# A change to a kernel

A Trainium2 kernel in Tile for eight cores. Each change is traced through the code before it is run; then its result is given, and at the end why.

## The inputs

From the reference program:

~~~python
D_MODEL = 1024
BATCH = 1
SEQ = 1024
DEPTH = 1
NSA_HEADS = 8
NSA_KV_GROUPS = 2
NSA_HEAD_DIM = 64
NSA_REP = NSA_HEADS // NSA_KV_GROUPS
NSA_BRANCHES = 3
CMP_STRIDE = 16
CMP_BLOCK = 2 * CMP_STRIDE
CMP_HIDDEN = 2 * NSA_HEAD_DIM
SLC_BLOCK = 64
SLC_TOPK = 8
WINDOW = 512
Q_BLOCK = 128
RET_HEADS = 4
RET_HEAD_DIM = 128
RET_CHUNK = 128
N_BRANCH = 2
BRANCH_WIDTH = NSA_HEADS * NSA_HEAD_DIM
D_FF = -(-8 * D_MODEL // (3 * 256)) * 256
EPS = 1e-6
NEG_INF = -1e9
FORCE_BONUS = 1e4
Q_W = NSA_HEADS * NSA_HEAD_DIM
KV_W = NSA_BRANCHES * 2 * NSA_KV_GROUPS * NSA_HEAD_DIM
NSA_GATE_W = NSA_HEADS * NSA_BRANCHES
RET_W = 4 * RET_HEADS * RET_HEAD_DIM
MERGE_W = N_BRANCH * D_MODEL
N_IN = Q_W + KV_W + NSA_GATE_W + RET_W + MERGE_W
kernel_name = 'hybrid_nsa_retention_block'
_drawn_inputs = setup_float32
def setup_float32(seed: int = 0) -> dict:
    key = jax.random.key(0)
    ks = jax.random.split(key, 16)
    f32 = jnp.float32
    def nrm(k, shape, scale):
        return jax.random.normal(k, shape, f32) * scale
    def gain(k, shape):
        return 1.0 + 0.01 * jax.random.normal(k, shape, f32)
    L, dh = DEPTH, NSA_HEAD_DIM
    return {
        'x': jax.random.normal(ks[0], (BATCH, SEQ, D_MODEL), f32),
        'norm1_g': gain(ks[1], (L, D_MODEL)),
        'w_in': nrm(ks[2], (L, D_MODEL, N_IN), D_MODEL ** -0.5),
        'nsa_q_norm': gain(ks[3], (L, dh)),
        'nsa_k_norm': gain(ks[4], (L, NSA_BRANCHES, dh)),
        'cmp_pe': nrm(ks[5], (L, 2, CMP_BLOCK, dh), 0.1),
        'cmp_w1': nrm(ks[6], (L, 2, CMP_BLOCK, dh, CMP_HIDDEN), (CMP_BLOCK * dh) ** -0.5),
        'cmp_w2': nrm(ks[7], (L, 2, CMP_HIDDEN, dh), CMP_HIDDEN ** -0.5),
        'ret_gn_g': gain(ks[8], (L, RET_HEADS, RET_HEAD_DIM)),
        'w_branch': nrm(ks[9], (L, N_BRANCH, BRANCH_WIDTH, D_MODEL), BRANCH_WIDTH ** -0.5),
        'w_out': nrm(ks[10], (L, D_MODEL, D_MODEL), D_MODEL ** -0.5),
        'norm2_g': gain(ks[11], (L, D_MODEL)),
        'ffn_w_gate': nrm(ks[12], (L, D_MODEL, D_FF), D_MODEL ** -0.5),
        'ffn_w_up': nrm(ks[13], (L, D_MODEL, D_FF), D_MODEL ** -0.5),
        'ffn_w_down': nrm(ks[14], (L, D_FF, D_MODEL), D_FF ** -0.5),
    }
def setup_float32(seed=0):
    import zlib
    import numpy as np
    out = dict(_drawn_inputs(seed))
    spreads = {}
    factors = {'norm1_g': 6.837,
     'nsa_q_norm': 8.0,
     'nsa_k_norm': 8.0,
     'cmp_pe': 3.299,
     'ret_gn_g': 8.0,
     'norm2_g': 8.0}
    for name, (base, spread) in spreads.items():
        noise = np.random.default_rng([zlib.crc32(name.encode()), seed]).standard_normal(out[name].shape)
        drawn = base * np.exp(spread * noise) if base else spread * noise
        out[name] = jnp.asarray(drawn.astype(out[name].dtype))
    for name, factor in factors.items():
        out[name] = (out[name] * factor).astype(out[name].dtype)
    return out
def setup_inputs():
    return {k: jnp.asarray(v).astype(jnp.bfloat16) for k, v in setup_float32(0).items()}
~~~

## The kernel

This version passes the check below.

~~~python
import numpy as np
import ml_dtypes
import concourse.bass as bass
from concourse import mybir
BF = mybir.dt.bfloat16
F32 = mybir.dt.float32
AF = mybir.ActivationFunctionType
OP = mybir.AluOpType
AX = mybir.AxisListType
NEG = -1e9
EPS = 1e-6
def input_shard_spec():
    return {"x": (None, ("core_a", "core_b", "hbm"), None)}
def _tables():
    bf = ml_dtypes.bfloat16
    p = np.arange(128)
    h2, i = p // 64, p % 64
    cf, cb, qa = [], [], []
    for pid in range(8):
        g, j, r = pid // 4, pid % 4, pid // 2
        gam = 1.0 - 2.0 ** (-5.0 - r)
        F = [np.stack([np.full(128, gam ** 128.0), (h2 == 0) * 1.0, (h2 == 1) * 1.0], 1)]
        B = []
        s = np.arange(4)
        n = np.arange(63)
        t = 256 * s[None, :] + 64 * j + i[:, None]
        ok = ((16 * n[None, None, :] + 31) <= t[:, :, None]).reshape(128, 252)
        B.append(np.where(ok, 0.0, NEG))
        jb = np.arange(16)[None, None, :]
        cur = (4 * s + j)[None, :, None]
        forced = (jb == 0) | (jb == cur) | (jb == cur - 1)
        bon = np.where(jb > cur, NEG, np.where(forced, 1e4, 0.0))
        F.append(np.broadcast_to(bon, (128, 4, 16)).reshape(128, 64))
        rel = p[None, :] - p[:, None]
        F.append(np.where(rel >= 0, gam ** np.maximum(rel, 0.0), 0.0))
        F.append(ok.reshape(128, 4, 63).any(2) * 1.0)
        F.append((i[:, None] == i[None, :]) * 1.0)
        cf.append(np.concatenate(F, 1))
        kk = np.arange(256)
        q = 64 * j + i
        diag = np.where(kk[None, :] <= q[:, None], 0.0, NEG)
        lo = np.where(kk[None, :] > q[:, None], 0.0, NEG)
        B += [diag, lo]
        for m in (diag, lo):
            mt = m.T.reshape(2, 128, 128)
            B.append(mt.transpose(1, 0, 2)[:, :, 0:64].reshape(128, 128))
        B.append(np.broadcast_to(gam ** (p + 1.0), (128, 128)))
        A = np.zeros((128, 4, 2, 32))
        for hp in range(2):
            A[:, :, hp, 0] = A[:, :, hp, 1] = (2.0 ** -(4.0 * g + 2 * h2 + hp + 1))[:, None]
        B.append(A[:, 0].reshape(128, 64))
        cb.append(np.concatenate(B, 1))
        qa.append(A.transpose(3, 1, 2, 0).reshape(32, 1024))
    k = np.arange(1024)
    ka = np.zeros((32, 1088))
    ka[0, :1024], ka[1, :1024], ka[2, :1024] = 128 * (k // 128), k % 128, 1.0
    ka[3 + k // 64, k] = 1.0
    ce = 16 * np.arange(64) + 31
    ka[0, 1024:], ka[1, 1024:] = 128 * (ce // 128), ce % 128
    ov = np.zeros((128, 16))
    cs = 16 * np.arange(63)
    ss = 64 * np.arange(16)
    ov[:63] = (cs[:, None] <= ss[None, :] + 63) & (cs[:, None] + 31 >= ss[None, :])
    gr = 1.0 - 2.0 ** (-5.0 - np.arange(4))
    kd = gr[None, :] ** (127.0 - p[:, None])
    cp = np.concatenate([np.eye(128), ov], 1)
    return (np.stack(cf).astype(np.float32), np.stack(cb).astype(bf), np.stack(qa).astype(bf), ka.astype(bf), cp.astype(bf), kd.astype(np.float32))
def kernel(tc, ins, outs):
    from contextlib import ExitStack
    nc = tc.nc
    V, S, G, T = nc.vector, nc.scalar, nc.gpsimd, nc.tensor
    pid = nc.partition_id()
    j = pid % 4
    ds = bass.ds
    cf_np, cb_np, qa_np, ka_np, cp_np, kd_np = _tables()
    cfd = nc.inline_tensor(cf_np, name="cfd")
    cbd = nc.inline_tensor(cb_np, name="cbd")
    qad = nc.inline_tensor(qa_np, name="qad")
    kad = nc.inline_tensor(ka_np, name="kad")
    cpd = nc.inline_tensor(cp_np, name="cpd")
    kdd = nc.inline_tensor(kd_np, name="kdd")
    NP = cp_np.shape[1]
    NF, NB = cf_np.shape[2], cb_np.shape[2]
    groups = [list(range(8))]
    win = ins["w_in"][0].rearrange("(k p) n -> p k n", p=128)
    es = ExitStack()
    with es:
        cst = es.enter_context(tc.sbuf_pool(name="cst", bufs=1, side="left"))
        per = es.enter_context(tc.sbuf_pool(name="per", bufs=1, side="right", reuse_waits="tile"))
        ps = es.enter_context(tc.psum_pool(name="ps", bufs=1))
        S.preload_act_table_set("natural_log_exp_and_others")
        ld = nc.sync.dma_start
        stream = []
        Sync = mybir.DependencyInfo(mybir.DependencyClass.Sync, mybir.DependencyReason.DATA)
        gate = []
        def sdma(out, in_):
            ins_ = ld(out=out, in_=in_)
            if gate:
                tc.add_manual_dep(ins_.ins, gate.pop().ins.name, Sync, reason="send first")
            if len(stream) >= 4:
                tc.add_manual_dep(ins_.ins, stream[-4].ins.name, Sync, reason="pace")
            stream.append(ins_)
        def wdma(out, in_):
            m = min(4, out.shape[1])
            n = out.shape[1] // m
            for h in range(m):
                sdma(out[:, h * n:(h + 1) * n], in_[:, h * n:(h + 1) * n])
        rings = [(per, "w8", 9)]
        def w8(shape):
            p_, tag, n = rings[-1]
            return p_.tile(shape, BF, name=tag, tag=tag, bufs=n)
        def bank(tag="S"):
            return ps.tile([128, 512], F32, name=tag, tag=tag, bufs=2)
        def bankb(tag="tr"):
            return ps.tile([128, 1024], BF, name=tag, tag=tag, bufs=1)
        def bank1(tag="acc"):
            return ps.tile([128, 512], F32, name=tag, tag=tag, bufs=1)
        rab = cst.tile([128, 8, 32], F32, name="rab")
        rq = cst.tile([128, 8, 256], BF, name="rq")
        KT = [cst.tile([96, 1024], BF, name=f"KT{b}") for b in range(2)]
        vaug = cst.tile([128, 8, 194], BF, name="vaug")
        rret = cst.tile([128, 8, 512], BF, name="rret")
        rr = cst.tile([128, 8, 128], BF, name="rr")
        ry = cst.tile([128, 8, 128], BF, name="ry")
        KTr = [KT[b][0:64, :].rearrange("p (r f) -> p r f", r=8) for b in range(2)]
        es2 = ExitStack()
        cc = es2.enter_context(tc.collective(replica_groups=groups, shared_outs=[rab[:], rq[:], KTr[0], KTr[1], vaug[:], rret[:], rr[:], ry[:]], sems=7))
        a2a = "R p S f -> S p R f"
        x_t = cst.tile([128, 1024], BF, name="x_t")
        sdma(x_t[:], ins["x"][0])
        attp = tc.sbuf_pool(name="att", bufs=1, side="left")
        at_ = attp.__enter__()
        early = tc.sbuf_pool(name="early", bufs=1, side="right")
        ep = early.__enter__()
        g1B = ep.tile([128, 1024], BF, name="g1B")
        sdma(g1B[:], ins["norm1_g"][0].partition_broadcast(128))
        cbp = cst.tile([128, NP], BF, name="cbp")
        ld(out=cbp[:], in_=cpd[:, :])
        def wcols(c0, n):
            t_ = w8([128, 8, n])
            if n > 256:
                wdma(t_[:], win[:, :, c0:c0 + n])
            else:
                for h in range(2):
                    sdma(t_[:, 4 * h:4 * h + 4], win[:, 4 * h:4 * h + 4, c0:c0 + n])
            return t_
        gq = cst.tile([64, 4], BF, name="gq")
        ld(out=gq[:, 0:1], in_=ins["nsa_q_norm"][0].rearrange("(d o) -> d o", o=1))
        ld(out=gq[:, 1:4], in_=ins["nsa_k_norm"][0].rearrange("b d -> d b"))
        wc = wcols(512, 256)
        pe = ep.tile([32, 2, 64], BF, name="pe")
        ld(out=pe[:], in_=ins["cmp_pe"][0].rearrange("v l d -> l v d"))
        wq = wcols(0, 512)
        w1 = w8([128, 32, 128])
        for kv in range(2):
            for lh in range(4):
                sdma(w1[kv * 64:(kv + 1) * 64, lh * 8:(lh + 1) * 8], ins["cmp_w1"][0, kv].rearrange("l d f -> d l f")[:, lh * 8:(lh + 1) * 8])
        wkv = wcols(768, 512)
        wzg = ep.tile([128, 8, 24], BF, name="wzg")
        ld(out=wzg[:], in_=win[:, :, 1280:1304])
        QT = [at_.tile([96, 4, 2, 2, 64], BF, name=f"QT{b}") for b in range(2)]
        KC = at_.tile([96, 64], BF, name="KC")
        for b in (1, 0):
            ld(out=KT[b][64:96, :], in_=kad[:, 0:1024])
        ld(out=KC[64:96, :], in_=kad[:, 1024:1088])
        ld(out=QT[1][64:96].rearrange("p a b c d -> p (a b c d)"), in_=qad[ds(pid, 1), :, :].rearrange("o p c -> p (o c)"))
        cb = at_.tile([128, NB], BF, name="cb")
        sdma(cb[:], cbd[ds(pid, 1), :, :].rearrange("o p c -> p (o c)"))
        w2 = at_.tile([128, 2, 64], BF, name="w2")
        ld(out=w2[:], in_=ins["cmp_w2"][0].rearrange("v f d -> f v d"))
        kdec = cst.tile([128, 4], F32, name="kdec")
        ld(out=kdec[:], in_=kdd[:, :])
        cf = at_.tile([128, NF], F32, name="cf")
        ld(out=cf[:], in_=cfd[ds(pid, 1), :, :].rearrange("o p c -> p (o c)"))
        gn = cst.tile([128, 4], BF, name="gn")
        ld(out=gn[:], in_=ins["ret_gn_g"][0].rearrange("r e -> e r"))
        gC, hm0, hm1 = (cf[:, c:c + 1] for c in range(3))
        bonus = cf[:, 3:67].rearrange("p (s j) -> p s j", s=4)
        DT = cf[:, 67:195]
        cmask = cb[:, 0:252].rearrange("p (s n) -> p s n", s=4)
        mrow = [cb[:, 252:508], cb[:, 508:764]]
        mT = [cb[:, 764 + m * 128:892 + m * 128].rearrange("p (k i) -> p k i", k=2) for m in range(2)]
        qdB = cb[:, 1020:1148]
        Ainit = cb[:, 1148:1212]
        rowok = cf[:, 195:199]
        fold = cf[:, 199:327]
        ident = cbp[:, 0:128]
        one = cst.tile([128, 1], F32, name="one")
        V.memset(one[:], 1.0)
        eps = cst.tile([128, 1], F32, name="eps")
        V.memset(eps[:], EPS)
        oned = cst.tile([128, 128], BF, name="oned")
        V.memset(oned[:], 1.0 / 128)
        qm = ep.tile([128, 8, 256], BF, name="qm")
        vmt = ep.tile([128, 8, 194], BF, name="vm")
        vm = vmt[:, :, 0:130].rearrange("p s (b d) -> p s b d", b=2)
        G.memset(vmt[:], 1.0)
        rm = ep.tile([128, 8, 4, 128], BF, name="rm")
        G.memset(rm[:, :, 2:4, :], 0.0)
        def rs_(t_):
            S.activation(t_, t_, AF.Ln, bias=eps[0:t_.shape[0], :])
            S.activation(t_, t_, AF.Exp, scale=-0.5)
        es.enter_context(tc.manual_schedule(engines={mybir.EngineType.PE, mybir.EngineType.Activation, mybir.EngineType.DVE, mybir.EngineType.Pool}))
        ss = cst.tile([128, 1], F32, name="ss")
        h = ep.tile([128, 1024], BF, name="h")
        S.activation(h[:], x_t[:], AF.Square, scale=1.0 / 32, accum_out=ss[:])
        rs_(ss[:])
        hT = cst.tile([128, 8, 128], BF, name="hT")
        tp = bankb()
        for n in range(2):
            hs = slice(n * 512, (n + 1) * 512)
            V.scalar_tensor_tensor(h[:, hs], x_t[:, hs], ss[:], g1B[:, hs], OP.mult, OP.mult)
        for k in range(8):
            T.transpose(tp[:, k * 128:(k + 1) * 128], h[:, k * 128:(k + 1) * 128], ident)
        for n in range(2):
            V.tensor_copy(hT[:, n * 4:n * 4 + 4].rearrange("p a b -> p (a b)"), tp[:, n * 512:(n + 1) * 512])
        def rowproj(w, n, tag="Z"):
            pt = bank(tag)
            for k in range(8):
                T.matmul(pt[:, 0:n], lhsT=hT[:, k], rhs=w[:, k, 0:n], start=(k == 0), stop=(k == 7))
            return pt
        def colproj(pt, w, c):
            for k in range(8):
                T.matmul(pt[:, c * 128:(c + 1) * 128], lhsT=w[:, k, c * 128:(c + 1) * 128], rhs=hT[:, k], start=(k == 0), stop=(k == 7))
        kg = cst.tile([64, 3], F32, name="kg")
        V.tensor_scalar(kg[:], gq[:, 1:4], 0.125, None, OP.mult)
        V.tensor_tensor(kg[:], kg[:], gq[:, 0:1].to_broadcast([64, 3]), OP.mult)
        wr = [wcols(1304, 512)]
        cs_ = {}
        def cmp1a():
            hid0 = at_.tile([128, 4, 64], F32, name="hid0")
            G.tensor_copy(hid0[:].rearrange("p a (r c) -> p a r c", r=8), rab[:].rearrange("p r (a c) -> p a r c", a=4))
            hid = at_.tile([128, 2, 63], F32, name="hid")
            hv = hid0[:].rearrange("p (v a) n -> p v a n", a=2)
            G.tensor_tensor(hid[:], hv[:, :, 0, 0:63], hv[:, :, 1, 1:64], OP.add)
            ge = at_.tile([128, 2, 63], F32, name="ge")
            G.tensor_tensor(ge[:], hid[:], hid[:], OP.mult)
            G.tensor_scalar(ge[:], ge[:], 0.044715, 1.0, OP.mult, OP.add)
            G.tensor_tensor(ge[:], ge[:], hid[:], OP.mult)
            G.tensor_scalar(ge[:], ge[:], -2.0 * 0.7978845608028654, 43.0, OP.mult, OP.min)
            cs_["hid"], cs_["ge"] = hid, ge
        def cmp1b():
            ge = cs_["ge"]
            S.activation(ge[:], ge[:], AF.Exp)
            S.activation(ge[:], ge[:], AF.Ln, bias=one[:])
            S.activation(ge[:], ge[:], AF.Exp, scale=-1.0)
        def cmp1c():
            hg = at_.tile([128, 2, 63], BF, name="hg")
            V.tensor_tensor(hg[:], cs_["hid"][:], cs_["ge"][:], OP.mult)
            pc = bank1()
            for kv in range(2):
                T.matmul(pc[0:63, kv * 64:(kv + 1) * 64], lhsT=hg[:, kv, :], rhs=w2[:, kv, :], start=True, stop=True)
            cs_["pc"] = pc
        pc_ = bank("Z")
        for gg in range(2):
            for kv in range(2):
                for k in range(8):
                    T.matmul(pc_[kv * 64:(kv + 1) * 64, gg * 128:(gg + 1) * 128], lhsT=wc[:, k, kv * 128 + gg * 64:kv * 128 + gg * 64 + 64], rhs=hT[:, k], start=(k == 0), stop=(k == 7))
        tpe = bankb()
        for kv in range(2):
            T.transpose(tpe[kv * 64:(kv + 1) * 64, 0:32], pe[:, kv, :], ident[0:32, 0:32])
        peT = ep.tile([128, 32], F32, name="peT")
        V.tensor_copy(peT[:], tpe[:, 0:32])
        kvp = ep.tile([128, 2, 16, 16], BF, name="kvp")
        for part in range(2):
            V.tensor_tensor(kvp[:, part], pc_[:, 0:256].rearrange("p (c l) -> p c l", l=16), peT[:, part * 16:(part + 1) * 16].unsqueeze(1).to_broadcast([128, 16, 16]), OP.add)
        pq = rowproj(wq, 512)
        qsq = ep.tile([128, 8, 64], F32, name="qsq")
        pqv = pq[:].rearrange("p (h d) -> p h d", d=64)
        qsm = ep.tile([128, 8], F32, name="qsm")
        qh = ep.tile([128, 8, 64], BF, name="qh")
        S.activation(qsq[:], pqv, AF.Square, scale=0.125)
        V.tensor_reduce(qsm[:], qsq[:], AX.X, OP.add)
        rs_(qsm[:])
        for n in range(2):
            V.tensor_tensor(qh[:, n * 4:n * 4 + 4], pqv[:, n * 4:n * 4 + 4], qsm[:, n * 4:n * 4 + 4].unsqueeze(2).to_broadcast([128, 4, 64]), OP.mult)
        kh = ep.tile([128, 2, 2, 64], BF, name="kh")
        ksq = ep.tile([128, 2, 2, 64], F32, name="ksq")
        ksm = ep.tile([128, 2, 2], F32, name="ksm")
        tqs = [bank(t_)[:].bitcast(BF) for t_ in ("S", "S")]
        for gg in range(2):
            for hp in range(2):
                for h2 in range(2):
                    c = hp * 2 + h2
                    T.transpose(tqs[gg][0:64, c * 128:(c + 1) * 128], qh[:, gg * 4 + h2 * 2 + hp, :], ident)
        qmv = qm[:].rearrange("p (g a b) (h i) -> p g a b h i", g=2, a=2, h=4)
        for jl in range(2):
            for gg in (1, 0):
                src = tqs[gg][0:64, 0:512].rearrange("p (h b i) -> p h b i", h=4, b=2)
                (V.tensor_copy if gg else S.copy)(qmv[0:64, gg, :, jl], src[:, :, jl, :].unsqueeze(1).to_broadcast([64, 2, 4, 64]))
        n2 = cc.remote_dma_broadcast_einops(rq[0:64], qm[0:64], remote_sem=cc.sems[0], rearrange=a2a)
        cc.wait_inc(cc.sems[0], n2, acquire=[rq[0:64]])
        pts = [bank("T"), bank("T")]
        for kv in range(2):
            for part in range(2):
                for l in range(16):
                    c = part * 16
                    T.matmul(pts[kv][:, c:c + 16], lhsT=w1[kv * 64:(kv + 1) * 64, part * 16 + l, :], rhs=kvp[kv * 64:(kv + 1) * 64, part, :, l], start=(l == 0), stop=(l == 15))
        hab = ep.tile([128, 8, 4, 8], F32, name="hab")
        for kv in range(2):
            pv_ = pts[kv][:, 0:32].rearrange("p (a g c) -> p a g c", a=2, g=2)
            for gg in range(2):
                S.copy(hab[:, gg * 4:(gg + 1) * 4, kv * 2:kv * 2 + 2], pv_[:, :, gg, :].unsqueeze(1).to_broadcast([128, 4, 2, 8]))
        n1 = cc.remote_dma_broadcast_einops(rab[:], hab[:].rearrange("p s a c -> p s (a c)"), remote_sem=cc.sems[3], rearrange=a2a)
        cc.wait_inc(cc.sems[3], n1, acquire=[rab[:]])
        pkvb = rowproj(wkv, 512)
        pkv = pkvb[:].rearrange("p (b v g d) -> p b v g d", b=2, v=2, g=2)
        cmp1a()
        S.activation(ksq[:], pkv[:, :, 0], AF.Square, scale=0.125)
        V.tensor_reduce(ksm[:], ksq[:], AX.X, OP.add)
        rs_(ksm[:])
        cmp1b()
        V.tensor_tensor(kh[:], pkv[:, :, 0], ksm[:].unsqueeze(3).to_broadcast([128, 2, 2, 64]), OP.mult)
        tks = [bank("T")[:].bitcast(BF) for b in range(2)]
        pzg = rowproj(wzg, 24, "S")
        for gg in range(2):
            for b in (1, 0):
                T.transpose(tks[b][0:64, gg * 128:(gg + 1) * 128], kh[:, b, gg, :], ident)
        cmp1c()
        km = ep.tile([64, 2, 8, 128], BF, name="km")
        for gg in range(2):
            for b in (1, 0):
                src = tks[b][0:64, gg * 128:(gg + 1) * 128].unsqueeze(1).to_broadcast([64, 4, 128])
                if b:
                    S.activation(km[:, b, gg * 4:(gg + 1) * 4, :], src, AF.Copy, scale=kg[:, b + 1:b + 2])
                else:
                    V.tensor_scalar(km[:, b, gg * 4:(gg + 1) * 4, :], src, kg[:, b + 1:b + 2], None, OP.mult)
        nk = 0
        for b in (1, 0):
            nk += cc.remote_dma_broadcast_einops(KTr[b], km[:, b], remote_sem=cc.sems[1], rearrange=a2a)
        cc.wait_inc(cc.sems[1], nk, acquire=[KTr[0], KTr[1]])
        def vsend_a():
            sg = ep.tile([128, 24], F32, name="sg")
            V.tensor_scalar(sg[:], pzg[:, 0:24], -1.0, 80.0, OP.mult, OP.min)
            S.activation(sg[:], sg[:], AF.Exp)
            cs_["sg"] = sg
            for gg in range(2):
                S.copy(vm[:, gg * 4:(gg + 1) * 4, :, 0:64], pkv[:, :, 1, gg, :].unsqueeze(1).to_broadcast([128, 4, 2, 64]))
        def vsend_b():
            sg = cs_["sg"]
            V.tensor_scalar(sg[:], sg[:], 1.0, None, OP.add)
            sgb = ep.tile([128, 24], BF, name="sgb")
            with nc.allow_low_precision("gates"):
                V.reciprocal(sgb[:], sg[:])
            tg = bankb()
            for gg in range(2):
                T.transpose(tg[64:76, gg * 128:(gg + 1) * 128], sgb[:, gg * 12:(gg + 1) * 12], ident)
            vmv = vmt[:].rearrange("p (g a b) f -> p g a b f", g=2, a=2)
            for gg in range(2):
                V.tensor_copy(vmv[64:76, gg, :, :, 130:194], tg[64:76, gg * 128:gg * 128 + 128].rearrange("p (b i) -> p b i", b=2).unsqueeze(1).to_broadcast([12, 2, 2, 64]))
            nv = cc.remote_dma_broadcast_einops(vaug[:], vmt[:], remote_sem=cc.sems[2], rearrange=a2a)
            cc.wait_inc(cc.sems[2], nv, acquire=[vaug[:]])
        wr += [wcols(1304 + n * 512, 512) for n in (1, 2)]
        zw = {n: wcols(2840 + n * 512, 512) for n in (0, 3, 4, 1, 2)}
        wbr = []
        for n in (1, 0):
            t_ = w8([128, 4, 1024])
            wdma(t_[:], ins["w_branch"][0, n].rearrange("(k p) d -> p k d", p=128))
            wbr.insert(0, t_)
        wo = []
        for n in range(2):
            t_ = w8([128, 4, 1024])
            wdma(t_[:], ins["w_out"][0].rearrange("(k p) d -> p k d", p=128)[:, n * 4:(n + 1) * 4, :])
            wo.append(t_)
        g2B = cst.tile([128, 1024], BF, name="g2B")
        sdma(g2B[:], ins["norm2_g"][0].partition_broadcast(128))
        ffd = [ins["ffn_w_gate"][0].rearrange("(k p) n -> p k n", p=128), ins["ffn_w_up"][0].rearrange("(k p) n -> p k n", p=128),
               ins["ffn_w_down"][0].rearrange("(k p) n -> p k n", p=128)]
        def len_(b):
            return 4 if b < 5 else 2
        fgu = []
        def load_gu(n):
            b, i = n // 2, n % 2
            W = len_(b) * 128
            t_ = w8([128, 8, 512])
            wdma(t_[:, :, 0:W], ffd[i][:, :, b * 512:b * 512 + W])
            fgu.append(t_)
        rmv = rm[:].rearrange("p (r h) a c -> p r h a c", h=2)
        rps = {}
        def ret_q(n, c):
            if c == 0:
                rps[n] = bank("Z")
            pt = rps[n]
            if n < 2:
                colproj(pt, wr[n], c)
                if c < 3:
                    return
                src = pt[:].rearrange("p (r c) -> p r c", r=4)
                for hf in range(2):
                    if n == 0:
                        S.copy(rmv[:, :, hf, 0, :], src)
                    else:
                        S.mul(rmv[:, :, hf, 1, :], src, 128.0 ** -0.5)
            else:
                for k in (2 * c, 2 * c + 1):
                    T.matmul(pt[:], lhsT=hT[:, k], rhs=wr[2][:, k, :], start=(k == 0), stop=(k == 7))
                if c < 3:
                    return
                src = pt[:].rearrange("p (r h c) -> p r h c", r=4, h=2)
                for hf in range(2):
                    sl = slice(hf * 64, (hf + 1) * 64)
                    S.copy(rmv[:, :, hf, 2, sl], src[:, :, hf, :])
                for hf in range(2):
                    sl = slice(hf * 64, (hf + 1) * 64)
                    V.tensor_tensor(rmv[:, :, hf, 3, sl], src[:, :, hf, :], kdec[:].unsqueeze(2).to_broadcast([128, 4, 64]), OP.mult)
                inc = cc.remote_dma_broadcast_einops(rret[:], rm[:].rearrange("p s a c -> p s (a c)"), remote_sem=cc.sems[4], rearrange=a2a)
                cc.wait_inc(cc.sems[4], inc, acquire=[rret[:]])
                free_early()
        gz = cst.tile([128, 16, 128], BF, name="gz")
        sgr = cst.tile([128, 4, 128], F32, name="sgr")
        zcs = {}
        def zm_q(n, c):
            if c == 0:
                zcs["p", n] = bank("Z")
            pt = zcs["p", n]
            colproj(pt, zw[n], c)
            if c == 3:
                zcs[n] = zc = at_.tile([128, 512], F32, name="zc", tag="zc", bufs=2)
                V.tensor_scalar(zc[:], pt[:], -43.0, None, OP.max)
        def zm_b(n):
            zc = zcs[n]
            ze = at_.tile([128, 512], F32, name="ze", tag="ze", bufs=1)
            S.activation(ze[:], zc[:], AF.Exp, scale=-1.0)
            S.activation(ze[:], ze[:], AF.Ln, bias=one[:])
            if n == 0:
                S.activation(ze[:], ze[:], AF.Exp, scale=-1.0)
                G.tensor_tensor(ze[:], zc[:], ze[:], OP.mult)
                G.tensor_tensor(sgr[:], ze[:].rearrange("p (r c) -> p r c", r=4), gn[:].unsqueeze(2).to_broadcast([128, 4, 128]), OP.mult)
            else:
                S.activation(gz[:, (n - 1) * 4:n * 4].rearrange("p a b -> p (a b)"), ze[:], AF.Exp, scale=-1.0)
        A = at_.tile([128, 2, 4, 2, 32], BF, name="A")
        gt = at_.tile([128, 4, 2, 3], F32, name="gt")
        gtv = gt[:].rearrange("p s a b -> p s (a b)")
        rqv = rq[:].rearrange("p (s b) f -> p s b f", b=2)[:, :, ds((pid // 2) % 2, 1), :]
        def qt_copy(b):
            V.tensor_copy(QT[b][0:64].rearrange("p s a b i -> p s (a b i)"), rqv[0:64].rearrange("p s o f -> p s (o f)"))
        for b in (1, 0):
            V.tensor_copy(A[:, b].rearrange("p s h c -> p s (h c)"), Ainit.unsqueeze(1).to_broadcast([128, 4, 64]))
        gav = vaug[:].rearrange("p (s b) f -> p s b f", b=2)[:, :, ds((pid // 2) % 2, 1), :]
        def gates():
            sgD = at_.tile([128, 4, 2, 64], BF, name="sgD")
            V.tensor_copy(sgD[64:76], gav[64:76, :, :, 130:194].to_broadcast([12, 4, 2, 64]))
            cs_["sgD"] = sgD
        def gates_b():
            sgD = cs_["sgD"]
            tg = bankb()
            for s in range(4):
                T.transpose(tg[:, s * 12:(s + 1) * 12], sgD[64:76, s].rearrange("p a i -> p (a i)"), ident[64:76, 64:76])
            sgv = tg[:, 0:48].rearrange("p (s h c) -> p s h c", s=4, h=2)
            V.tensor_scalar(gtv, sgv[:, :, 0, :], hm0, None, OP.mult)
            V.scalar_tensor_tensor(gtv, sgv[:, :, 1, :], hm1, gtv, OP.mult, OP.add)
        ovb = cbp[0:63, 128:144]
        ya = at_.tile([128, 4, 2, 64], F32, name="ya")
        VC = at_.tile([64, 64], BF, name="VC")
        cm = at_.tile([128, 8], F32, name="cm")
        ce = at_.tile([128, 504], F32, name="ce")
        cev = ce[:].rearrange("p (a n) -> p a n", a=8)
        PTc = at_.tile([64, 4, 2, 2, 64], BF, name="PTc")
        imp = at_.tile([128, 4, 16], F32, name="imp")
        def cmp2a():
            pc = cs_["pc"]
            kcs = at_.tile([64, 1], F32, name="kcs")
            kcj = at_.tile([64, 64], F32, name="kcj")
            S.activation(kcj[0:63, :], pc[0:63, 0:64], AF.Square, scale=0.125, accum_out=kcs[0:63, :])
            rs_(kcs[0:63, :])
            kch = at_.tile([64, 64], BF, name="kch")
            V.tensor_scalar(kch[0:63, :], pc[0:63, 0:64], kcs[0:63, :], None, OP.mult)
            V.tensor_copy(VC[0:63, :], pc[0:63, 64:128])
            cs_["kch"] = kch
        def cmp3():
            tkc = bankb()
            T.transpose(tkc[0:64, 0:63], cs_["kch"][0:63, :], ident[0:63, 0:63])
            V.tensor_scalar(KC[0:64, 0:63], tkc[0:64, 0:63], kg[:, 0:1], None, OP.mult)
        def cmp4a():
            pS = bank("T")
            for s in range(4):
                for hp in range(2):
                    c = (s * 2 + hp) * 63
                    T.matmul(pS[:, c:c + 63], lhsT=QT[1][0:66, s, hp], rhs=KC[0:66, 0:63], start=True, stop=False)
                    T.matmul(pS[:, c:c + 63], lhsT=ident, rhs=cmask[:, s], start=False, stop=True)
            pSv = pS[:, 0:504].rearrange("p (a n) -> p a n", a=8)
            V.tensor_reduce(cm[:], pSv, AX.X, OP.max)
            V.tensor_tensor(cev, pSv, cm[:].unsqueeze(2).to_broadcast([128, 8, 63]), OP.subtract)
        def cmp4b():
            S.activation(ce[:], ce[:], AF.Exp)
        def cmp4c():
            V.tensor_reduce(cm[:], cev, AX.X, OP.add)
            V.reciprocal(cm[:], cm[:])
            V.tensor_tensor(cm[:].rearrange("p (s h) -> p s h", s=4), cm[:].rearrange("p (s h) -> p s h", s=4), rowok.unsqueeze(2).to_broadcast([128, 4, 2]), OP.mult)
            cp = at_.tile([128, 8, 64], BF, name="cp")
            V.tensor_tensor(cp[:, :, 0:63], cev, cm[:].unsqueeze(2).to_broadcast([128, 8, 63]), OP.mult)
            cs_["cp"] = cp
        def cmp5():
            tPs = [bankb(), bank("Z")[:].bitcast(BF)]
            for n in range(2):
                for a in range(4):
                    T.transpose(tPs[n][0:63, a * 128:(a + 1) * 128], cs_["cp"][:, n * 4 + a, 0:63], ident)
            for n in range(2):
                (S.copy if n else V.tensor_copy)(PTc[0:63, 2 * n:2 * n + 2].rearrange("p a b c d -> p (a b c d)"), tPs[n][0:63, 0:512])
        def cmp6a():
            pI = bank("Z")
            for s in range(4):
                for hp in range(2):
                    T.matmul(pI[:, s * 16:(s + 1) * 16], lhsT=PTc[0:63, s, hp], rhs=ovb, start=(hp == 0), stop=(hp == 1))
            i1 = at_.tile([128, 64], F32, name="i1")
            V.tensor_copy(i1[:], pI[:, 0:64])
            cs_["pI"] = pI
            cs_["i1"] = i1
        def cmp6c():
            T.matmul(cs_["pI"][:, 64:128], lhsT=fold, rhs=cs_["i1"][:], start=True, stop=True)
        def cmp6b():
            V.tensor_tensor(imp[:], cs_["pI"][:, 64:128].rearrange("p (s j) -> p s j", s=4), bonus, OP.add)
            t8 = at_.tile([128, 4, 8], F32, name="t8")
            irep = at_.tile([128, 4, 16], F32, name="irep")
            for s in range(4):
                V.max(out=t8[:, s], in_=imp[:, s])
            for s in range(4):
                V.match_replace(out=irep[:, s], in_to_replace=t8[:, s], in_values=imp[:, s], imm_value=-3e38)
            V.tensor_tensor(imp[:], imp[:], irep[:], OP.is_equal)
            V.tensor_scalar(A[:, 0, :, :, 3:19], imp[:].unsqueeze(2).to_broadcast([128, 4, 2, 16]), NEG, None, OP.mult)
        def cmp7():
            pOc = bank("T")
            for s in range(4):
                for hp in range(2):
                    a = s * 2 + hp
                    T.matmul(pOc[:, a * 64:(a + 1) * 64], lhsT=PTc[0:63, s, hp], rhs=VC[0:63, :], start=True, stop=True)
            V.tensor_tensor(ya[:], pOc[:].rearrange("p (s h d) -> p s h d", s=4, h=2), gt[:, :, :, 0:1].to_broadcast([128, 4, 2, 64]), OP.mult)
        def aug_write(b, s0, s1):
            tA = bankb()
            for s in range(s0, s1):
                for hp in range(2):
                    c = (s * 2 + hp) * 128
                    T.transpose(tA[64:96, c:c + 128], A[:, b, s, hp, :], ident)
            S.copy(QT[b][64:96, s0:s1].rearrange("p a b c d -> p (a b c d)"), tA[64:96, s0 * 256:s1 * 256])
        yT = cst.tile([128, 8, 128], BF, name="yT")
        pm = at_.tile([128, 2, 4, 2, 4], F32, name="pm")
        def kgroups(b, s):
            return list(range(0, s + 1)) if b == 0 else list(range(max(0, s - 2), s + 1))
        def mask_of(b, s, kq):
            return 0 if kq == s else (1 if (b == 1 and kq == s - 2) else None)
        def max_group(b, s, m):
            kq = kgroups(b, s)[m]
            K = 83 if b == 0 else 67
            pt = bank("S")
            mk = mask_of(b, s, kq)
            for hp in range(2):
                T.matmul(pt[:, hp * 256:(hp + 1) * 256], lhsT=QT[b][0:K, s, hp], rhs=KT[b][0:K, kq * 256:(kq + 1) * 256], start=True, stop=(mk is None))
                if mk is not None:
                    T.matmul(pt[:, hp * 256:(hp + 1) * 256], lhsT=ident, rhs=mrow[mk], start=False, stop=True)
            V.tensor_reduce(pm[:, b, s, :, m], pt[:].rearrange("p (h k) -> p h k", h=2), AX.X, OP.max)
        def att_aug(b, s):
            V.tensor_reduce(A[:, b, s, :, 2], pm[:, b, s, :, 0:len(kgroups(b, s))], AX.X, OP.max, negate=True)
        PTs = {}
        def exp_group(b, s, m):
            kq = kgroups(b, s)[m]
            K = 83 if b == 0 else 67
            if m == 0:
                PTs[b, s] = at_.tile([128, 4, 2, 256], BF, name="PT", tag="PT", bufs=3)
            pt = bank("T")
            mk = mask_of(b, s, kq)
            for kt in range(2):
                T.matmul(pt[:, kt * 256:(kt + 1) * 256], lhsT=KT[b][0:K, kq * 256 + kt * 128:kq * 256 + (kt + 1) * 128], rhs=QT[b][0:K, s], start=True, stop=(mk is None))
                if mk is not None:
                    T.matmul(pt[:, kt * 256:(kt + 1) * 256], lhsT=ident, rhs=mT[mk][:, kt, :].unsqueeze(1).to_broadcast([128, 4, 64]), start=False, stop=True)
            S.activation(PTs[b, s][:, m].rearrange("p a b -> p (a b)"), pt[:], AF.Exp)
        def att_pv(b, s):
            kgs = kgroups(b, s)
            PT = PTs[b, s]
            po = bank1()
            for hp in range(2):
                for m, kq in enumerate(kgs):
                    for kt in range(2):
                        T.matmul(po[:, hp * 65:(hp + 1) * 65], lhsT=PT[:, m, kt, hp * 128:(hp + 1) * 128], rhs=vaug[:, kq * 2 + kt, b * 65:(b + 1) * 65],
                                 start=(m == 0 and kt == 0), stop=(m == len(kgs) - 1 and kt == 1))
            pov = po[:, 0:130].rearrange("p (h d) -> p h d", h=2)
            cd = at_.tile([128, 2], F32, name="cd", tag="cd", bufs=2)
            V.reciprocal(cd[:], pov[:, :, 64])
            V.tensor_tensor(cd[:], cd[:], gt[:, s, :, b + 1], OP.mult)
            for hp in range(2):
                V.scalar_tensor_tensor(ya[:, s, hp], pov[:, hp, 0:64], cd[:, hp:hp + 1], ya[:, s, hp], OP.mult, OP.add)
        ybs = {}
        def att_fin1(s):
            ybs[s] = at_.tile([128, 128], BF, name="yb", tag="yb", bufs=2)
            V.tensor_copy(ybs[s][:], ya[:, s].rearrange("p h d -> p (h d)"))
        def att_fin2(s):
            ty = bankb()
            T.transpose(ty[:, 0:128], ybs[s][:], ident)
            V.tensor_copy(yT[:, 2 * s:2 * s + 2, :], ty[:, 0:128].unsqueeze(1).to_broadcast([128, 2, 128]))
        rv4 = rret[:].rearrange("p r (a c) -> p r a c", a=4)
        oT = cst.tile([128, 8, 128], BF, name="oT")
        st = at_.tile([128, 8, 128], F32, name="st")
        stb = at_.tile([128, 8, 128], BF, name="stb")
        qdT = at_.tile([128, 8, 128], BF, name="qdT")
        kr = at_.tile([128, 8, 128], BF, name="kr")
        def ret1():
            G.tensor_tensor(qdT[:], rv4[:, :, 0, :], qdB.unsqueeze(1).to_broadcast([128, 8, 128]), OP.mult)
            tk = bankb()
            for c in range(8):
                T.transpose(tk[:, c * 128:(c + 1) * 128], rv4[:, c, 1, :], ident)
            S.copy(kr[:].rearrange("p a b -> p (a b)"), tk[:])
        rst = []
        def ret2a():
            for n in range(2):
                pt = bank("Z")
                rst.append(pt)
                for c in range(n * 4, min(n * 4 + 4, 7)):
                    T.matmul(pt[:, (c % 4) * 128:(c % 4 + 1) * 128], lhsT=kr[:, c], rhs=rv4[:, c, 3, :], start=True, stop=True)
        def ret2b():
            S.copy(st[:, 1:5].rearrange("p a b -> p (a b)"), rst[0][:])
            S.copy(st[:, 5:8].rearrange("p a b -> p (a b)"), rst[1][:, 0:384])
        def ret2c(c):
            V.scalar_tensor_tensor(st[:, c + 1], st[:, c], gC, st[:, c + 1], OP.mult, OP.add)
            if c == 6:
                G.tensor_copy(stb[:, 1:8], st[:, 1:8])
        ret_at = []
        def ret3(n):
            pt = bank("Z")
            for c in range(4):
                T.matmul(pt[:, c * 128:(c + 1) * 128], lhsT=rv4[:, n * 4 + c, 1, :], rhs=rv4[:, n * 4 + c, 0, :], start=True, stop=True)
            at = at_.tile([128, 4, 128], BF, name="at", tag="at", bufs=2)
            V.tensor_tensor(at[:], pt[:].rearrange("p (c i) -> p c i", c=4), DT.unsqueeze(1).to_broadcast([128, 4, 128]), OP.mult)
            ret_at.append(at)
        def ret4(n):
            po = bank("Z")
            for c in range(4):
                ch = n * 4 + c
                if ch > 0:
                    T.matmul(po[:, c * 128:(c + 1) * 128], lhsT=stb[:, ch], rhs=qdT[:, ch], start=True, stop=False)
                T.matmul(po[:, c * 128:(c + 1) * 128], lhsT=rv4[:, ch, 2, :], rhs=ret_at[n][:, c], start=(ch == 0), stop=True)
            S.copy(oT[:, n * 4:(n + 1) * 4].rearrange("p a b -> p (a b)"), po[:])
            if n == 1:
                inc = cc.remote_dma_broadcast_einops(rr[:], oT[:], remote_sem=cc.sems[5], rearrange=a2a)
                cc.wait_inc(cc.sems[5], inc, acquire=[rr[:]])
        yr = cst.tile([128, 4, 128], BF, name="yr")
        yrf = yr[:].rearrange("p a b -> p (a b)")
        yc = cst.tile([128, 512], F32, name="yc")
        yR = cst.tile([128, 4, 128], BF, name="yR")
        def gn1():
            rv = rr[:].rearrange("p (r h) f -> p r h f", h=2)
            V.tensor_tensor(yr[:], rv[:, :, 0], rv[:, :, 1], OP.add)
            pmu = bank("Z")
            T.matmul(pmu[:], lhsT=oned[:], rhs=yrf, start=True, stop=True)
            V.tensor_tensor(yc[:], yrf, pmu[:], OP.subtract)
        ysq = cst.tile([128, 512], BF, name="ysq")
        def gn2a():
            S.activation(ysq[:], yc[:], AF.Square)
        def gn2b():
            pv = bank("Z")
            T.matmul(pv[:], lhsT=oned[:], rhs=ysq[:], start=True, stop=True)
            yrs = at_.tile([128, 512], F32, name="yrs")
            S.activation(yrs[:], pv[:], AF.Ln, bias=eps[:])
            S.activation(yrs[:], yrs[:], AF.Exp, scale=-0.5)
            V.tensor_tensor(yc[:], yc[:], yrs[:], OP.mult)
            V.tensor_tensor(yR[:].rearrange("p a b -> p (a b)"), yc[:], sgr[:].rearrange("p a b -> p (a b)"), OP.mult)
        def free_early():
            early.__exit__(None, None, None)
            er = es.enter_context(tc.sbuf_pool(name="er", bufs=1, side="right", reuse_waits="tile"))
            rings.append((er, "w8b", 3))
            for n in range(3):
                load_gu(n)
            rings.pop()
            for n in range(3, 8):
                load_gu(n)
        tbd = [yc[:], sgr[:].rearrange("p a b -> p (a b)")]
        ups = {}
        def u_q(br, n, c, out, mul=None):
            if c == 0:
                ups[br, n] = bank("S" if br else "T")
            u = ups[br, n]
            dc = n * 4 + c
            for k in range(4):
                rhs = yNv[0][:, k // 2, :, k % 2, :] if br == 0 else yR[:, k]
                T.matmul(u[:, c * 128:(c + 1) * 128], lhsT=wbr[br][:, k, dc * 128:(dc + 1) * 128], rhs=rhs, start=(k == 0), stop=(k == 3))
            if c == 3:
                V.tensor_tensor(out, u[:], gz[:, br * 8 + n * 4:br * 8 + n * 4 + 4].rearrange("p a b -> p (a b)"), OP.mult)
        yNv = []
        def send_y():
            inc = cc.remote_dma_broadcast_einops(ry[:], yT[:], remote_sem=cc.sems[6], rearrange=a2a)
            cc.wait_inc(cc.sems[6], inc, acquire=[ry[:]])
        named = {"vsa": vsend_a, "vsb": vsend_b, "cmp2a": cmp2a, "cmp3": cmp3, "cmp4a": cmp4a, "cmp4b": cmp4b, "cmp4c": cmp4c, "cmp5": cmp5,
                 "cmp6a": cmp6a, "cmp6c": cmp6c, "cmp6b": cmp6b, "cmp7": cmp7, "gates": gates, "gatesb": gates_b, "ret1": ret1, "ret2a": ret2a,
                 "ret2b": ret2b, "gn1": gn1, "gn2a": gn2a, "gn2b": gn2b, "Y": send_y, "aug3": lambda: aug_write(0, 3, 4), "augr": lambda: aug_write(0, 0, 3)}
        family = {"M": max_group, "E": exp_group, "P": att_pv, "A1": att_aug, "A2": lambda b, s: aug_write(b, s, s + 1), "F1": att_fin1, "F2": att_fin2,
                  "q": qt_copy, "R": ret_q, "Z": zm_q, "B": zm_b, "ret2c": ret2c, "ret3": ret3, "ret4": ret4, "U": lambda n, c: u_q(1, n, c, tbd[n])}
        program = """
            vsa vsb q1 cmp2a R00 q0 R01 cmp3 R02 cmp4a R03 cmp4b M130 cmp4c R10 M122 R11 R12 M100 R13 cmp5 M121 A110 R20 cmp6a
            M110 R21 cmp6c A210 R22 cmp6b R23 M132 gates M120 A112 augr E100 Z00 Z01 gatesb M111 Z02 cmp7 aug3 M131 M000 Z03 A100
            P10 A212 Z30 B0 Z31 Z32 A113 A111 A200 M031 M030 Z33 E120 M032 ret30 E121 ret1 M033 E000 M011 A213 ret2a ret2b P00
            ret2c1 E122 ret2c2 A211 A103 ret2c3 ret2c4 ret2c5 E130 Z40 Z41 ret2c6 E131 M010 E110 A203 P12 M020 E111 A101 E132 M022
            ret40 P11 E030 E031 A201 ret31 M021 A102 E032 P13 F10 E033 ret41 A202 E010 E011 P03 F20 E020 Z42 F13 E021 P01 E022 F23
            F11 Z43 P02 F21 B4 Z10 Z11 Z12 F12 gn1 F22 gn2a Z13 gn2b B3 Z20 Z21 Z22 Z23 U00 Y U01 U10 B1 U11 U12 U13 B2 U02 U03
        """
        for step in program.split():
            if step in named:
                named[step]()
            else:
                key = max((k for k in family if step.startswith(k)), key=len)
                family[key](*(int(d) for d in step[len(key):]))
        load_gu(8)
        load_gu(9)
        attp.__exit__(None, None, None)
        lp = es.enter_context(tc.sbuf_pool(name="late", bufs=1, side="left", reuse_waits="tile"))
        fdn = []
        def load_dn(b):
            t_ = w8([128, 4, 1024]) if b < 5 else lp.tile([128, 2, 1024], BF, name="fd5")
            wdma(t_[:, 0:len_(b)], ffd[2][:, b * 4:b * 4 + len_(b), :])
            fdn.append(t_)
        load_gu(10)
        load_gu(11)
        rings.append((lp, "w8c", 4))
        for b in range(4):
            load_dn(b)
        rings.pop()
        load_dn(4)
        load_dn(5)
        mx = lp.tile([128, 8, 128], BF, name="mx")
        yN1 = lp.tile([128, 2, 256], BF, name="yN1")
        V.tensor_copy(yN1[:], ry[:].rearrange("p (g a b) f -> p g a (b f)", g=2, a=2)[:, :, ds(pid % 2, 1), :].rearrange("p g o f -> p g (o f)"))
        yNv.append(yN1[:].rearrange("p g (s h i) -> p g s h i", s=2, h=2))
        for n in range(2):
            ta = lp.tile([128, 512], F32, name="ta", tag="ta", bufs=2)
            for c4 in range(4):
                u_q(0, n, c4, ta[:])
            V.tensor_tensor(mx[:, n * 4:n * 4 + 4].rearrange("p a b -> p (a b)"), ta[:], tbd[n], OP.add)
        x2 = lp.tile([128, 1024], F32, name="x2")
        x2s = lp.tile([128, 2], F32, name="x2s")
        for n in range(2):
            pt = bank("Z")
            for k in range(8):
                T.matmul(pt[:], lhsT=mx[:, k], rhs=wo[k // 4][:, k % 4, n * 512:(n + 1) * 512], start=(k == 0), stop=(k == 7))
            V.tensor_tensor(x2[:, n * 512:(n + 1) * 512], x_t[:, n * 512:(n + 1) * 512], pt[:], OP.add)
            junk = lp.tile([128, 512], BF, name="junk2", tag="junk2", bufs=1)
            S.activation(junk[:], x2[:, n * 512:(n + 1) * 512], AF.Square, scale=1.0 / 32, accum_out=x2s[:, n:n + 1])
        r2 = lp.tile([128, 1], F32, name="r2")
        V.tensor_tensor(r2[:], x2s[:, 0:1], x2s[:, 1:2], OP.add)
        rs_(r2[:])
        warm = lp.tile([128, 1], F32, name="warm")
        S.activation(warm[:], r2[:], AF.Silu)
        h2r = lp.tile([128, 1024], BF, name="h2r")
        for n in range(2):
            hs = slice(n * 512, (n + 1) * 512)
            V.scalar_tensor_tensor(h2r[:, hs], x2[:, hs], r2[:], g2B[:, hs], OP.mult, OP.mult)
        tp = bankb()
        for k in range(8):
            T.transpose(tp[:, k * 128:(k + 1) * 128], h2r[:, k * 128:(k + 1) * 128], ident)
        h2T = lp.tile([128, 8, 128], BF, name="h2T")
        for n in range(2):
            (V.tensor_copy if n else S.copy)(h2T[:, n * 4:n * 4 + 4].rearrange("p a b -> p (a b)"), tp[:, n * 512:(n + 1) * 512])
        es2.close()
        fT = []
        for b in range(6):
            nch = len_(b)
            W = nch * 128
            pgt, put = bank("S"), bank("T")
            for (pp, w) in ((pgt, fgu[2 * b]), (put, fgu[2 * b + 1])):
                for c in range(nch):
                    for k in range(8):
                        T.matmul(pp[:, c * 128:(c + 1) * 128], lhsT=w[:, k, c * 128:(c + 1) * 128], rhs=h2T[:, k], start=(k == 0), stop=(k == 7))
            sl_ = lp.tile([128, 512], BF, name="sl_", tag="sl_", bufs=2)
            S.activation(sl_[:, 0:W], pgt[:, 0:W], AF.Silu)
            f = lp.tile([128, 4, 128], BF, name="fT", tag="fT", bufs=6)
            V.tensor_tensor(f[:, 0:nch].rearrange("p a b -> p (a b)"), sl_[:, 0:W], put[:, 0:W], OP.mult)
            fT.append(f)
        every = [per.tile([128, 8, 512], BF, name="w8", tag="w8", bufs=9) for n in range(2)]
        orr = outs[0][0].rearrange("(r p) d -> p r d", p=128)
        for n in range(2):
            po = bank("Z")
            for b in range(6):
                for c in range(len_(b)):
                    ch = b * 4 + c
                    T.matmul(po[:], lhsT=fT[b][:, c], rhs=fdn[b][:, c, n * 512:(n + 1) * 512], start=(ch == 0), stop=(ch == 21))
            ot = lp.tile([128, 512], BF, name="ot", tag="ot", bufs=2)
            V.tensor_tensor(ot[:], x2[:, n * 512:(n + 1) * 512], po[:], OP.add)
            with tc.collective(replica_groups=groups, shared_outs=[every[n][:]], sems=1) as c2:
                (sem,) = c2.sems
                inc = c2.remote_dma_broadcast_einops(every[n][:], ot[:], remote_sem=sem, repeat="R p f -> S p R f")
                c2.wait_inc(sem, inc, acquire=[every[n][:]])
            for hf in range(2):
                nc.sync.dma_start(out=orr[:, hf * 4:(hf + 1) * 4, n * 512:(n + 1) * 512], in_=every[n][:, hf * 4:(hf + 1) * 4, :])
~~~

## The check

Each version is built for the chip and then run in the instruction-level simulator with its race detector on. The run must end, and the outputs must be finite and agree with the reference within bounds. A version can fail by a data race, a semaphore race, a deadlock, NaN or inf, wrong values, a read of memory that it has not written, or a refusal by the build. The simulator fills memory that was never written with NaN and refuses most reads of bytes that still belong to an earlier tile. Tile gives a tile its slot at its first write; tiles of one tag take their slots in the order in which the code first writes them, while other ready work may be reordered; a deadlock over slots is found when the kernel is built.

## Change 1, to the kernel above

~~~diff
--- before.py
+++ after.py
@@ -2,6 +2,7 @@
 import ml_dtypes
 import concourse.bass as bass
 from concourse import mybir
+from concourse.libnrt import PhysicalAddress, get_dma_mask_from_physical, logical_to_physical_core_id
 BF = mybir.dt.bfloat16
 F32 = mybir.dt.float32
 AF = mybir.ActivationFunctionType
@@ -65,6 +66,8 @@
     kd = gr[None, :] ** (127.0 - p[:, None])
     cp = np.concatenate([np.eye(128), ov], 1)
     return (np.stack(cf).astype(np.float32), np.stack(cb).astype(bf), np.stack(qa).astype(bf), ka.astype(bf), cp.astype(bf), kd.astype(np.float32))
+def _phys(logical, node):
+    return logical_to_physical_core_id(logical, node)
 def kernel(tc, ins, outs):
     from contextlib import ExitStack
     nc = tc.nc
@@ -122,10 +125,24 @@
         rret = cst.tile([128, 8, 512], BF, name="rret")
         rr = cst.tile([128, 8, 128], BF, name="rr")
         ry = cst.tile([128, 8, 128], BF, name="ry")
+        cst_e2 = cst.tile([128, 8, 256], BF, name="e2")
         KTr = [KT[b][0:64, :].rearrange("p (r f) -> p r f", r=8) for b in range(2)]
         es2 = ExitStack()
         cc = es2.enter_context(tc.collective(replica_groups=groups, shared_outs=[rab[:], rq[:], KTr[0], KTr[1], vaug[:], rret[:], rr[:], ry[:]], sems=7))
         a2a = "R p S f -> S p R f"
+        def gather_root(c2, sem, dst, src):
+            for arm in tc.SwitchCoreId([mybir.EngineType.Pool]):
+                rank, node = arm.logical % 8, arm.node_id_4
+                first = arm.logical - rank
+                root = _phys(first, node)
+                if rank:
+                    pa = PhysicalAddress.from_phys(root, node_id=node)
+                    c2.remote_dma(dst[:, rank, :], src, remote_sem=sem, pid=pa.pnc, routing_id=pa.rid, dma_engine_mask=get_dma_mask_from_physical(arm.pa.phys, root))
+                else:
+                    inc = sum(bin(get_dma_mask_from_physical(_phys(first + q, node), root)).count("1") for q in range(1, 8))
+                    if sem is c2.sems[0]:
+                        c2.wait_entry_barrier(synchronizes=every)
+                    c2.wait_inc(sem, inc, acquire=[dst])
         x_t = cst.tile([128, 1024], BF, name="x_t")
         sdma(x_t[:], ins["x"][0])
         attp = tc.sbuf_pool(name="att", bufs=1, side="left")
@@ -724,19 +741,18 @@
             V.tensor_tensor(mx[:, n * 4:n * 4 + 4].rearrange("p a b -> p (a b)"), ta[:], tbd[n], OP.add)
         x2 = lp.tile([128, 1024], F32, name="x2")
         x2s = lp.tile([128, 2], F32, name="x2s")
+        h2r = lp.tile([128, 1024], BF, name="h2r")
         for n in range(2):
             pt = bank("Z")
             for k in range(8):
                 T.matmul(pt[:], lhsT=mx[:, k], rhs=wo[k // 4][:, k % 4, n * 512:(n + 1) * 512], start=(k == 0), stop=(k == 7))
             V.tensor_tensor(x2[:, n * 512:(n + 1) * 512], x_t[:, n * 512:(n + 1) * 512], pt[:], OP.add)
-            junk = lp.tile([128, 512], BF, name="junk2", tag="junk2", bufs=1)
-            S.activation(junk[:], x2[:, n * 512:(n + 1) * 512], AF.Square, scale=1.0 / 32, accum_out=x2s[:, n:n + 1])
+            S.activation(h2r[:, n * 512:(n + 1) * 512], x2[:, n * 512:(n + 1) * 512], AF.Square, scale=1.0 / 32, accum_out=x2s[:, n:n + 1])
         r2 = lp.tile([128, 1], F32, name="r2")
         V.tensor_tensor(r2[:], x2s[:, 0:1], x2s[:, 1:2], OP.add)
         rs_(r2[:])
         warm = lp.tile([128, 1], F32, name="warm")
         S.activation(warm[:], r2[:], AF.Silu)
-        h2r = lp.tile([128, 1024], BF, name="h2r")
         for n in range(2):
             hs = slice(n * 512, (n + 1) * 512)
             V.scalar_tensor_tensor(h2r[:, hs], x2[:, hs], r2[:], g2B[:, hs], OP.mult, OP.mult)
@@ -747,6 +763,9 @@
         for n in range(2):
             (V.tensor_copy if n else S.copy)(h2T[:, n * 4:n * 4 + 4].rearrange("p a b -> p (a b)"), tp[:, n * 512:(n + 1) * 512])
         es2.close()
+        cuts = [(0, 512), (512, 256), (768, 256)]
+        every = [rret[:], rq[:], cst_e2[:]]
+        c2 = es.enter_context(tc.collective(replica_groups=groups, shared_outs=every, sems=3))
         fT = []
         for b in range(6):
             nch = len_(b)
@@ -761,19 +780,16 @@
             f = lp.tile([128, 4, 128], BF, name="fT", tag="fT", bufs=6)
             V.tensor_tensor(f[:, 0:nch].rearrange("p a b -> p (a b)"), sl_[:, 0:W], put[:, 0:W], OP.mult)
             fT.append(f)
-        every = [per.tile([128, 8, 512], BF, name="w8", tag="w8", bufs=9) for n in range(2)]
         orr = outs[0][0].rearrange("(r p) d -> p r d", p=128)
-        for n in range(2):
+        for n in range(3):
+            c0, W = cuts[n]
             po = bank("Z")
             for b in range(6):
                 for c in range(len_(b)):
                     ch = b * 4 + c
-                    T.matmul(po[:], lhsT=fT[b][:, c], rhs=fdn[b][:, c, n * 512:(n + 1) * 512], start=(ch == 0), stop=(ch == 21))
-            ot = lp.tile([128, 512], BF, name="ot", tag="ot", bufs=2)
-            V.tensor_tensor(ot[:], x2[:, n * 512:(n + 1) * 512], po[:], OP.add)
-            with tc.collective(replica_groups=groups, shared_outs=[every[n][:]], sems=1) as c2:
-                (sem,) = c2.sems
-                inc = c2.remote_dma_broadcast_einops(every[n][:], ot[:], remote_sem=sem, repeat="R p f -> S p R f")
-                c2.wait_inc(sem, inc, acquire=[every[n][:]])
-            for hf in range(2):
-                nc.sync.dma_start(out=orr[:, hf * 4:(hf + 1) * 4, n * 512:(n + 1) * 512], in_=every[n][:, hf * 4:(hf + 1) * 4, :])
+                    T.matmul(po[:, 0:W], lhsT=fT[b][:, c], rhs=fdn[b][:, c, c0:c0 + W], start=(ch == 0), stop=(ch == 21))
+            ot = lp.tile([128, W], BF, name=f"ot{n}")
+            V.tensor_tensor(ot[:], x2[:, c0:c0 + W], po[:, 0:W], OP.add)
+            gather_root(c2, c2.sems[n], every[n], ot[:])
+            nc.sync.dma_start(out=orr[:, 0, c0:c0 + W], in_=ot[:])
+            nc.sync.dma_start(out=orr[:, 1:8, c0:c0 + W], in_=every[n][:, 1:8, :])
~~~

### Trace

1. The diff, hunk by hunk.
 - Imports of `PhysicalAddress`, `get_dma_mask_from_physical` and `logical_to_physical_core_id`, plus the helper `_phys`.
 - A new `cst` tile `cst_e2` [128, 8, 256] BF, 4096 B per partition.
 - A new `gather_root`: a Pool switch over core ids. A non-zero rank sends into `dst[:, rank, :]`. Rank 0 waits.
 - `h2r` is created earlier and takes the Square output. `junk2` goes.
 - After `es2.close()`, a collective `c2` with `shared_outs` rret, rq, e2 and 3 semaphores.
 - The down projection runs in three cuts (512, 256, 256), tiles `ot0..ot2`. The two `w8` gather tiles, the two collectives and their broadcasts go. Two output DMAs per cut.

2. Space, since the kernel is near its limit.
 - `per`: 9 × 8192 = 73728 B.
 - `cst`: 1024 rab + 4096 rq + 4096 KT + 3104 vaug + 8192 rret + 4096 rr and ry + 4096 e2 + 2048 x_t. With hT, g2B, gz, sgr, yT, oT, yr, yc, yR, ysq and the small tiles it comes to 50808 B.
 - `att`: 54772 B, of which PT is 12288 and zc is 4096.
 - `early`: 31200 B, of which rm is 8192, qm 4096 and km 4096.
 - The sum is 210508 B. Rounding small tiles to 32 B adds about 300 B, giving about 210.8 kB against the about 208 KiB that the Trainium skill on SBUF gives as usable.
 - Late phase: `per` 73728, `cst` 50808, `er` 24576, and `late`: 4096 fd5 + 32768 w8c + 2048 mx + 1024 yN1 + 4096 ta + 4096 x2 + 2048 h2r + 2048 h2T + 2048 sl_ + 6144 fT + 2048 ot, plus small ones, about 62560.
 - That sum is about 211.8 kB with rounding, so roughly 1.1 kB is free. It fits, narrowly.

3. `h2r` as a dump. Square for n=0 writes columns 0:512 and for n=1 columns 512:1024. `V.scalar_tensor_tensor(h2r[:, hs], x2[:, hs], ...)` later overwrites both halves without reading them. It needs `r2`, which follows both accumulations, and Tile tracks the write-after-write between ScalarE and VectorE. The sums use `accum_out`, so bf16 rounding of the dump does not touch them. Closed.

4. Cuts and banks.
 - n=0: c0=0, W=512. n=1: c0=512, W=256. n=2: c0=768, W=256; the end is 1024.
 - The rhs is `fdn[b][:, c, c0:c0 + W]` with last column 1023. 22 chunks run, start at ch=0 and stop at ch=21, so each accumulation begins by clearing its bank's `has_written` bits.
 - `bank("Z")` has two buffers. The third cut takes the first cut's bank after the VectorE add that reads it. The output fits one bank.
 - VectorE reads x2 in SBUF and one PSUM operand, which is legal.
 - Shapes at the send: `every[0]` is rret, [128, 8, 512], slice [128, 512] against ot0 [128, 512]. rq and e2 are [128, 8, 256] against [128, 256]. They agree.

5. Does a sender overwrite rret or rq while the root still reads them?
 - rret is last read by the `ret` steps and rq by `qt_copy`, all before the late phase on each core, but other cores may run ahead.
 - `c2` names all three in `shared_outs`, and the root runs `c2.wait_entry_barrier(synchronizes=every)` on the first cut, before its first `wait_inc`.
 - Senders use `c2.remote_dma` of the same collective. The former code had no explicit barrier call either: its broadcast sits directly inside the collective, and only the rank that sends nothing now calls the barrier itself. That split is consistent with a send taking the barrier.
 - How a send waits is inside the builder and is left out here. Nothing printed shows an unguarded write.
 - `every` is a closure name of `kernel`, assigned before the first call of `gather_root`. Closed as a name.

6. Semaphore counts. The root awaits the sum over q=1..7 of the bit count of `get_dma_mask_from_physical(_phys(first + q, node), root)`. Sender q uses the mask from `arm.pa.phys` to `root`, the same pair of arguments. Each cut has its own semaphore, so increments of cut 1 cannot fill the wait for cut 0. The DMA page of the Trainium skill warns against two transfers in flight sharing one semaphore with partial waits. Here seven senders share one, but the root waits for the full total, so no intermediate value is used.

7. Deadlock? Senders never wait on the root's later arms, and past the entry barrier the root waits only for sends that all seven ranks issue after their own `ot`. The collectives are nested cleanly: `es2.close()` comes before `c2` opens. `c2` joins `es` after the pools and so exits before them. The removed `w8` tiles no longer demand slots at the end, and e2 has its own slot in `cst`. No cycle appears.

8. Source lifetime. `ot0`, `ot1` and `ot2` are separate names with one slot each, so a send still reading ot0 is not overwritten by the next cut. The local store `orr[:, 0, c0:c0 + W]` only reads `ot`.

9. What does the root store? Row block 0 comes from its own `ot`, and rows 1..7 from `every[n][:, 1:8, :]`, written by ranks 1..7. `orr` maps r to rows r·128, and x is sharded by core along the sequence, so rank q's block is rows q·128 onward. All 1024 columns and 8 blocks are covered. The store follows `acquire=[dst]`, so it reads landed data.

10. What do ranks 1..7 store? The same two DMAs stand outside the switch.
 - In block 0 they place their own rows, which are wrong for that place.
 - In blocks 1..7 they place local bytes: old retention data from rret, from rq partitions 0:64 attention data and 64:128 never written, and from e2 nothing ever written.
 - So their own outputs hold stale values and NaN, in e2 for certain on every schedule.
 - Is that a failure? It is if every core's output is compared, or if the simulator refuses such a DMA. The check names filling with NaN and refusing bytes that still belong to an earlier tile. rret, rq and e2 belong to live tiles, and Tile sees the acquire in the switch as a write.
 - Whether the output is taken from rank 0 alone is not printed. The function is built round that assumption, with a full, correct result on rank 0.

11. Weighing. Space, values on rank 0, semaphore counts and banks close. The riskiest new access is the store of `every[2][:, 1:8, :]`: on rank 0 it is closed by `c2.wait_inc(sem, inc, acquire=[dst])`, on ranks 1..7 by nothing but the possible absence of a comparison there. The forecast leans towards a pass, with NaN in the other cores' outputs as the main alternative.

Verdict before the run: it passes the check (chance of passing: 66 in 100).

### Result

The version read memory that it had not written, or went out of bounds.

~~~text
concourse.bass_interp.WorkerFailure: Worker process crashed during simulation: 2 (exit code 1), 8 (exit code 1)
Worker 2 raised RuntimeError: Attempt to read data for sbuf tensor rq_112 (id: 7) accessed memory that's partially uninitialized
(The other workers' errors are in this exception's `raised`, and on stderr.)
~~~

## Trying a fix

Step 10 found it: `rq_112`, "partially uninitialized", is `rq` at cut 1's block 1:8 store, likely on non-root ranks; workers 2 and 8 are named. `cst_e2` would fail next. Both need local bytes before `cc` opens; zeros there keep the gather and both stores unchanged.

~~~diff
--- before.py
+++ after.py
@@ -127,4 +127,6 @@
         ry = cst.tile([128, 8, 128], BF, name="ry")
         cst_e2 = cst.tile([128, 8, 256], BF, name="e2")
+        G.memset(rq[64:128], 0.0)
+        G.memset(cst_e2[:], 0.0)
         KTr = [KT[b][0:64, :].rearrange("p (r f) -> p r f", r=8) for b in range(2)]
         es2 = ExitStack()
~~~

Peers fill `rq[0:64]` and the memset fills the other half; `cst_e2` is written whole, so every store reads written bytes. Both memsets precede `cc` and `c2`, so pushes to the root should land later. No tile is added. The main risk is that ranks 1..7 still produce finite but wrong outputs, which fails if they are compared; a race in the gather that the crash hid is the smaller one. Chance of passing: 74 in 100.

The patched version passed the check.

The run confirms that two memsets suffice for the check; it was not run on a chip. They only quiet it: ranks 1 to 7 still store meaningless rows, now partly zeros. The change is kept at the price of two Pool writes. Issuing the stores on rank 0 alone would remove the unwritten reads themselves; that was not run. "Both need local bytes before `cc` opens" is too strict: each needs them before its store and, since rank 0 runs the same memsets, before `c2` opens, or the zeros could fall on rows that peers sent. Neither memset was tested alone.

## Why change 1 failed

The deciding rule is the check's own: a store may not read memory that was never written, whichever core's output counts. Before the change each `every[n]` was fully written on every core by the broadcast. Now no send of `c2` reaches ranks 1 to 7, so there `rq[64:128]` and all of `cst_e2` are still unwritten when the stores read them.

On a chip, rank 0's rows come from real sends, so its result is unharmed; the junk lies in the other ranks' output. Not run.

The trace in hindsight. Step 10 is where it went wrong. It had the unwritten partitions on ranks 1 to 7, then asked whether outputs are compared, and let that question decide. The check lists a read of unwritten memory as a failure in itself. The patched version passed although those ranks' rows are still meaningless.

The same step excused the read because the buffers "belong to live tiles, and Tile sees the acquire in the switch as a write". That answers the stale-tile refusal only. `c2.wait_inc(sem, inc, acquire=[dst])` delivers no bytes on a non-root rank; it declares a count, and only in the root's arm.

Step 11 repeated the slip by ranking NaN as the alternative, when the store's read is stopped first. Steps 1, 6 and 7 have the root itself wait; `wait_inc` by default holds no engine: later accesses of `dst` wait for its count.

To carry over. When a broadcast becomes a gather to one core but the store of the gathered buffer stays outside the per-core switch, check on a non-root core who wrote every partition of that buffer, since an unwritten read fails this check even where the output is not used.
